# A change to a kernel

A Trainium2 kernel in raw Bass. Each change is traced through the code before it is run; then its result is given, and at the end why.

## The inputs

From the reference program:

~~~python
D_MODEL = 1024
BATCH = 1
SEQ = 256
DEPTH = 2
N_META = 16
D_CONV = 512
CONV_A_WIDTH = 3
DN_HEADS = 4
DN_HEAD_DIM = 128
DN_DIM = DN_HEADS * DN_HEAD_DIM
DN_CONV_WIDTH = 4
DN_CHUNK = 64
D_MIX = D_CONV + DN_DIM
IN_DIM = 3 * D_CONV + 4 * DN_DIM + 2 * DN_HEADS
SWA_HEADS = 16
SWA_KV_HEADS = 4
SWA_HEAD_DIM = 64
SWA_WINDOW = 128
SWA_BLOCK = 128
D_FF = 2816
FFN_CONV_WIDTH = 3
EPS = 1e-6
N_EVEN = (DEPTH + 1) // 2
N_ODD = DEPTH // 2
N_HEADS = 16
HEAD_DIM = D_MODEL // N_HEADS
D_FF_2 = 4 * D_MODEL
N_MIXERS = 2
N_A_LAYERS = (DEPTH + 1) // 2
N_B_LAYERS = DEPTH // 2
NUM_BUCKETS = 32
MAX_DISTANCE = 128
MOBA_BLOCK = 256
MOBA_TOPK = 3
MOBA_Q_CHUNK = 64
DSA_Q_LORA = 256
DSA_KV_LORA = 256
IDX_HEADS = 8
IDX_DIM = 64
DSA_TOPK_MAX = 256
DSA_Q_CHUNK = 128
DSA_IN_DIM = DSA_Q_LORA + DSA_KV_LORA + IDX_DIM + IDX_HEADS
NEG = -1e30
_drawn_inputs = setup_inputs
def setup_inputs(seed=0):
    out = dict(first_inputs(seed))
    for name, value in second_inputs(seed + 1).items():
        if name != "x":
            out[name + "_2"] = value
    return out
def setup_inputs(seed=0):
    import zlib
    import numpy as np
    out = dict(_drawn_inputs(seed))
    spreads = {}
    factors = {'swa_q_norm_w': 5.555,
     'swa_k_norm_w': 5.458,
     'swa_sinks': 8.0,
     'dsa_g_q_2': 3.002,
     'dsa_g_kv_2': 4.969}
    for name, (base, spread) in spreads.items():
        noise = np.random.default_rng([zlib.crc32(name.encode()), seed]).standard_normal(out[name].shape)
        drawn = base * np.exp(spread * noise) if base else spread * noise
        out[name] = __import__('jax').numpy.asarray(drawn.astype(out[name].dtype))
    for name, factor in factors.items():
        out[name] = (out[name] * factor).astype(out[name].dtype)
    return out
~~~

## The kernel

This version passes the check below. Parts that the changes do not touch are left out, as marked.

~~~python
from contextlib import ExitStack
import numpy as np
import concourse.bass as bass
from concourse import mybir
F32 = mybir.dt.float32
F32R = mybir.dt.float32r
ALU = mybir.AluOpType
ACT = mybir.ActivationFunctionType
AX_X = mybir.AxisListType.X
P = 128
D = 1024
KD = D // P
META = 16
SEQ = 256
# ... lines 15 to 22 left out
HEADS = 16
HD = 64
# ... lines 25 to 38 left out
RING = 4
BANKS = 4
AHEAD = 3
# ... lines 42 to 51 left out
    at, out = 0, {}
# ... lines 53 to 58 left out
class Linear:
    def __init__(self, name, tiles, chunks, per_tile, per_piece, piece0, tile0):
        self.name, self.tiles, self.chunks = name, tiles, chunks
        self.per_tile, self.per_piece = per_tile, per_piece
        self.piece0, self.tile0 = piece0, tile0
        self.pieces = tiles * per_tile // per_piece
        self.width = chunks * per_piece // per_tile * P
def plan():
    out, piece, tile = {}, 0, 0
    for name, tiles, chunks, per_tile, per_piece in LINEARS:
# ... lines 69 to 72 left out
LIN, NPIECES = plan()
WIDTHS = [lin.width for lin in LIN.values() for _ in range(lin.pieces)]
IN_UP = 3
def build(nc, x_t, weights, params_d, consts_d, rel_scratch, out_t, last=None, dump=None):
    ctx = ExitStack()
    with ctx:
        sems = {}
        def S(name):
            if name not in sems:
                sems[name] = ctx.enter_context(nc.semaphore(name))
            return sems[name]
# ... lines 84 to 87 left out
        def place(at, name, shape, dt=F32):
# ... lines 89 to 105 left out
        y_hi = sb("y_hi", [P, KD, T], F32R)
        y_lo = sb("y_lo", [P, KD, T], F32R)
        prm = sb("prm", [P, NPARAM])
        cst = sb("cst", [P, NCONST])
        rstd = sb("rstd", [P, T])
# ... lines 111 to 123 left out
        a_hi, at = place(u_at, "a_hi", [P, GATES, T], F32R)
        a_lo, _ = place(at, "a_lo", [P, GATES, T], F32R)
        m_hi, at = place(u_at, "m_hi", [P, DFF2 // P, SEQ], F32R)
# ... lines 127 to 142 left out
        bank = [ctx.enter_context(nc.psum_tensor(f"bank{i}", [P, 512], F32)) for i in range(8)]
        ident = C("ident")
# ... lines 145 to 149 left out
        evac_done = S("evac_done")
        x_hi_ready, x_lo_ready = S("x_hi_ready"), S("x_lo_ready")
        y_hi_ready, y_lo_ready = S("y_hi_ready"), S("y_lo_ready")
# ... lines 153 to 162 left out
        Y0 = {"mix_out": 0, "swa_out": 8, "moba_out": 16, "dsa_q": 24, "dsa_out": 28}
# ... lines 164 to 195 left out
        def act_round(act, g, i=0, step=RING):
            if g >= END_PIECE:
                return
            slot, turn = at_piece(g, i, step)
            act.wait_ge(landed[slot], 16 * (g // RING + 1) + i * (16 * step // RING))
            if g >= RING:
                act.wait_ge(piece_used, g - RING + 1 + i * step)
            nc.scalar.activation(w_hi[:, slot, 0:WIDTHS[g]], raw[:, slot, 0:WIDTHS[g]],
                                 ACT.Copy).then_inc(hi_ready, 1)
        def dve_rest(dve, g, i=0, step=RING):
            if g >= END_PIECE:
                return
            slot, _ = at_piece(g, i, step)
            dve.wait_ge(hi_ready, g + 1 + i * step)
            nc.vector.tensor_tensor(w_lo[:, slot, 0:WIDTHS[g]], raw[:, slot, 0:WIDTHS[g]],
                                    w_hi[:, slot, 0:WIDTHS[g]].bitcast(F32),
                                    ALU.subtract).then_inc(lo_ready, 1)
        def wait_tile(eng, lin, t, i=0, step=0):
            pieces = (t // lin.per_piece + 1) * lin.per_tile
            eng.wait_ge(piece_used, lin.piece0 + pieces + i * (step * lin.per_tile // lin.per_piece))
        def tile_bank(lin, t):
            if lin is LIN["mix_in"] and t >= A0_TILE:
                return bank[BANKS - 1]
            return bank[(lin.tile0 + t) % BANKS]
        def pe_tile(pe, lin, t, i=0, step=0, ready=None):
            a, n = cols(lin.name)
            out = tile_bank(lin, t)[:, 0:n]
            if lin.tile0 + t >= BANKS:
                pe.wait_ge(evac_done, lin.tile0 + t - BANKS + 1 + i * step)
            for q in range(lin.per_tile):
                g = lin.piece0 + t // lin.per_piece * lin.per_tile + q
                slot = g % RING
                pe.wait_ge(lo_ready, g + 1 + i * (step * lin.per_tile // lin.per_piece))
                k = lin.chunks // lin.per_tile
                for c in range(k):
                    w0 = (t % lin.per_piece * k + c) * P
                    whi, wlo = w_hi[:, slot, w0:w0 + P], w_lo[:, slot, w0:w0 + P]
                    chunk = q * k + c
                    if ready is not None:
                        ready(chunk)
                    xh, xl = inputs(lin.name, chunk)
                    end = chunk == lin.chunks - 1
                    nc.tensor.matmul(out, whi, xh, start=(chunk == 0), stop=False)
                    nc.tensor.matmul(out, whi, xl, start=False, stop=False)
                    mm = nc.tensor.matmul(out, wlo, xh, start=False, stop=end)
                if t % lin.per_piece == lin.per_piece - 1:
                    mm.then_inc(piece_used, 1)
# ... lines 243 to 248 left out
        def pe_linear(pe, name, tiles=None):
            lin = LIN[name]
            tiles = tiles or lin.tiles
            def ready(c):
                if name in NORMS:
                    pe.wait_ge(x_lo_ready, 8 * NORMS[name] + c + 1)
                elif name in A0:
                    pe.wait_ge(a_lo_ready, A0[name] + c + 1)
                elif name == "dsa_kv":
                    pe.wait_ge(y_lo_ready, Y0["dsa_q"] + 2 + c + 1)
                else:
                    pe.wait_ge(y_lo_ready, Y0[name] + c + 1)
            for t in range(min(4, tiles)):
                pe_tile(pe, lin, t, ready=ready if t == 0 else None)
                if name == "mix_in" and t == 2:
                    pe.wait_ge(loaded, 16)
                    nc.tensor.matmul(bank[7][0:HEADS, 0:VLEN],
                                     prm[0:BUCKETS, PARAM_AT["rel"][0]:PARAM_AT["rel"][0] + HEADS],
                                     C("onehot", BUCKETS), start=True, stop=True).then_inc(S("rel_done"), 1)
                if t == (2 if name == "mix_in" else 0) and name in NORMS:
                    norm_sum(pe, name)
            rounds = tiles // 4 - 1
            if lin.per_piece == 1 and rounds > 0:
                with pe.Fori(0, rounds) as i:
                    for t in range(4):
                        pe_tile(pe, lin, 4 + t, i, 4)
                rest = range(4 * (rounds + 1), tiles)
            else:
                rest = range(4, tiles)
            for t in rest:
                pe_tile(pe, lin, t)
        def act_std(act, name):
            k = NORMS[name]
            n = SEQ if name in SECOND or name == "final" else T
            act.wait_ge(ms_done, k + 1)
            nc.scalar.activation(std[:, 0:n], bank[4][:, 0:n], ACT.Sqrt, bias=eps[:, 0:1],
                                 scale=1.0 / D).then_inc(std_done, 1)
        def dve_rstd(dve, name):
            k = NORMS[name]
            n = SEQ if name in SECOND or name == "final" else T
            dve.wait_ge(std_done, k + 1)
            nc.vector.reciprocal(rstd[:, 0:n], std[:, 0:n]).then_inc(rstd_done, 1)
            dve.wait_ge(rstd_done, k + 1)
# ... lines 292 to 326 left out
        def dve_resid(dve, name):
# ... lines 328 to 330 left out
            for t in range(lin.tiles):
# ... lines 332 to 334 left out
                nc.vector.tensor_tensor(h[:, t, a:a + n], tile_bank(lin, t)[:, 0:n], h[:, t, a:a + n],
                                        ALU.add).then_inc(evac_done, 1)
# ... lines 337 to 340 left out
        def act_resid(act, name):
            lin = LIN[name]
            for t in range(lin.tiles):
                for q in range(lin.per_tile):
                    act_round(act, lin.piece0 + t * lin.per_tile + q + AHEAD)
                act.wait_ge(evac_done, lin.tile0 + t + 1)
                if RESID[name] != "final":
                    act_x_hi(act, RESID[name], t)
        def pool_resid(pool, name):
            lin = LIN[name]
            for t in range(lin.tiles):
                pool.wait_ge(evac_done, lin.tile0 + t + 1)
# ... lines 353 to 366 left out
        def dve_gated(dve, name):
# ... lines 368 to 370 left out
            def product(j, i):
                dve.wait_ge(S("silu_done"), p0 + j + 1 + 2 * i)
                dve.wait_ge(evac_done, lin.tile0 + 2 * j + 2 + 4 * i)
# ... lines 374 to 380 left out
            def slot_a(j, i):
# ... lines 382 to 387 left out
                nc.vector.tensor_tensor(gb[:, j % 2, IN_UP:], tile_bank(lin, 2 * j)[:, 0:T], rstd[:],
                                        ALU.mult).then_inc(evac_done, 1)
            def slot_b(j, i):
# ... lines 391 to 397 left out
                nc.vector.tensor_tensor(vr[:, j % 2, :], tile_bank(lin, 2 * j + 1)[:, 0:T], rstd[:],
                                        ALU.mult).then_inc(evac_done, 1)
# ... lines 400 to 408 left out
        def act_gated(act, name):
# ... lines 410 to 412 left out
            def high(j, i):
                act.wait_ge(a_ready, p0 + j + 1 + 2 * i)
                nc.scalar.activation(a_hi[:, j + 2 * i, :], av[:, j % 2, :],
                                     ACT.Copy).then_inc(a_hi_ready, 1)
# ... lines 417 to 422 left out
            def slot_b(j, i):
                act_round(act, lin.piece0 + 2 * j + 1 + AHEAD, i, 4)
                act.wait_ge(evac_done, lin.tile0 + 2 * j + 1 + 4 * i)
# ... lines 426 to 452 left out
        rr, at = place(where[y_lo.name] + 4 * T, "rr", [P, 512])
# ... lines 454 to 494 left out
        def dve_mix(dve, name):
# ... lines 496 to 507 left out
            def slot(t, i):
                def rest():
                    dve_rest(dve, lin.piece0 + t + AHEAD, i, 4)
                def read_out():
                    wait_tile(dve, lin, t, i, 4)
                    nc.vector.tensor_tensor(gb[:, t % 2, IN_UP:], tile_bank(lin, t)[:, 0:T], rstd[:],
                                            ALU.mult).then_inc(evac_done, 1)
# ... lines 515 to 522 left out
            def plain(t, dst, n=P):
                wait_tile(dve, lin, t)
                nc.vector.tensor_tensor(dst, tile_bank(lin, t)[0:n, 0:T], rstd[0:n, :],
                                        ALU.mult).then_inc(evac_done, 1)
            def side(k):
# ... lines 528 to 538 left out
                if part == 2:
# ... lines 540 to 546 left out
                    dve.wait_ge(evac_done, lin.tile0 + t + 1)
# ... lines 548 to 685 left out
        def y_low(dve, name, c, y, a=0, n=T):
            dve.wait_ge(y_hi_ready, Y0[name] + c + 1)
            nc.vector.tensor_tensor(y_lo[:, c, a:a + n], y, y_hi[:, c, a:a + n].bitcast(F32),
                                    ALU.subtract).then_inc(y_lo_ready, 1)
        def act_mix(act, name):
# ... lines 691 to 703 left out
            def tap3(t, i):
                act.wait_ge(evac_done, lin.tile0 + t + 1 + 4 * i)
# ... lines 706 to 709 left out
            def side(k):
# ... lines 711 to 713 left out
                if k < 4:
                    act.wait_ge(evac_done, lin.tile0 + t + 1)
# ... lines 716 to 731 left out
            act.wait_ge(evac_done, lin.tile0 + BA + 1)
            act_link(act, nc.scalar.activation(g1[0:4, :], braw[0:4, :], ACT.Abs,
                                               bias=prm_col("dt_bias", 0, 4)))
# ... lines 735 to 737 left out
            nc.scalar.activation(g2[0:4, :], g1[0:4, :], ACT.Ln, bias=1.0).then_inc(S("gates_act"), 1)
# ... lines 739 to 744 left out
            for hd in range(4):
                act.wait_ge(S("bc_done"), hd + 1)
                nc.scalar.activation(decb[:, hd, :], BC[hd][:, 0:T], ACT.Copy).then_inc(
# ... lines 748 to 774 left out
            for level, n in INVERSE:
# ... lines 776 to 778 left out
                dst = xm_of(n)[0:c, 0:w] if level == 1 else p_of(n)[0:c, 0:w]
                nc.scalar.activation(dst, INV_BANKS[n][0][0:c, 0:w], ACT.Copy).then_inc(p_ready[n], 1)
                if level <= 5 and n == (0 if level <= LEVELS[0] else 2):
                    side(7 + level)
            for n, (t0, c) in enumerate(CH):
                act.wait_ge(S("vn_done"), n + 1)
                nc.scalar.activation(vn[0:c, :], bank[1][0:c, :], ACT.Copy).then_inc(S("vn_ready"), 1)
                act.wait_ge(S("ot_done"), n + 1)
                nc.scalar.activation(oT[:, :, t0:t0 + c], bank[2][:, 0:4 * c].rearrange(
                    "p (h c) -> p h c", h=4), ACT.Copy).then_inc(S("o_ready"), 1)
# ... lines 789 to 798 left out
        def y_high(act, name, c, y, count, a=0, n=T):
            act.wait_ge(S("y_ready"), count)
            nc.scalar.activation(y_hi[:, c, a:a + n], y, ACT.Copy).then_inc(y_hi_ready, 1)
        def pool_mix(pool, name):
# ... lines 803 to 808 left out
            def glu(j):
                pool.wait_ge(evac_done, LIN[name].tile0 + A0_TILE + 3 * j + 2)
# ... lines 811 to 834 left out
        def pe_mix(pe, name):
            lin = LIN[name]
            pe_linear(pe, name, SIDE0)
            def side(k):
                if k >= 4:
                    pe.wait_ge(evac_done, lin.tile0 + SIDE0 + k)
# ... lines 841 to 850 left out
            for n, (t0, c) in enumerate(CH):
                tr = nc.tensor.transpose(bank[6][0:c, n * 36:(n + 1) * 36], ba[0:36, t0:t0 + c],
                                         ident[0:36, 0:36])
            tr.then_inc(S("cols_ps"), 1)
            for b in range(16):
# ... lines 856 to 863 left out
                rows = 36 if b < 8 else 8
# ... lines 865 to 879 left out
            for i, (x, n) in enumerate(ROWS):
# ... lines 881 to 883 left out
                for hd in range(4):
                    tr = nc.tensor.transpose(bank[4 - 4 * (i % 2)][0:c, hd * P:(hd + 1) * P],
                                             qkv[:, x + hd, t0:t0 + c], ident)
                tr.then_inc(S("rows_done"), 1)
# ... lines 888 to 977 left out
        def store_rounds(eng, lin, slot, rounds_static=1):
# ... lines 979 to 981 left out
            rounds = lin.tiles // 4 - rounds_static
# ... lines 983 to 986 left out
            for t in range(4 * (rounds_static + rounds), lin.tiles):
                slot(t, 0)
        def dve_store(dve, name, dst, scaled=0):
            lin = LIN[name]
            n = cols(name)[1]
            def slot(t, i):
                dve_rest(dve, lin.piece0 + t + AHEAD, i, 4)
                if t == 0:
                    dve_rstd(dve, name)
                wait_tile(dve, lin, t, i, 4)
                if t < scaled:
                    nc.vector.scalar_tensor_tensor(out=dst[:, t + 4 * i, :], in0=tile_bank(lin, t)[:, 0:n],
                                                   scalar=HD ** -0.5, in1=rstd[:, 0:n], op0=ALU.mult,
                                                   op1=ALU.mult).then_inc(evac_done, 1)
                else:
                    nc.vector.tensor_tensor(dst[:, t + 4 * i, :], tile_bank(lin, t)[:, 0:n],
                                            rstd[:, 0:n], ALU.mult).then_inc(evac_done, 1)
            store_rounds(dve, lin, slot, 2 if scaled else 1)
        def act_store(act, name, scaled=0):
            lin = LIN[name]
            def slot(t, i):
                act_round(act, lin.piece0 + t + AHEAD, i, 4)
                if t == 0:
                    act_std(act, name)
# ... lines 1011 to 1023 stand in the diff
                self.s = {k: S(f"att_{k}") for k, _ in signals}
                self.before = {k: attended.get(k, 0) for k, _ in signals}
                for k, per_head in signals:
# ... lines 1027 to 1046 stand in the diff
                    if u:
                        at.wait(pe, "pt", pt_count(at, u))
                    for ba_, cuts, base_ in ((4, at.cuts_a, 0), (5 if at.sink else 4, at.cuts_b,
                                                                0 if at.sink else 2 * P)):
                        for j, (c0, c, _) in enumerate(cuts):
# ... lines 1052 to 1064 stand in the diff
                            pe.wait_ge(S("meta_pt"), 1)
                        nc.tensor.matmul(ob[r, 0:META], at.v(u, 2, META), ptm[:, META * u:META * (u + 1)],
                                         start=True, stop=True)
                    for cuts, base_, q0 in ((at.cuts_b, 3 * P if at.sink else 2 * P, off),
                                            (at.cuts_a, 0, off + P)):
                        for j, (c0, c, chunk) in enumerate(cuts):
                            mm = nc.tensor.matmul(ob[r, q0:q0 + P], at.v(u, chunk, c),
                                                  at.pt[0:c, u % 2, base_ + j * P:base_ + (j + 1) * P],
                                                  start=(j == 0), stop=(j == len(cuts) - 1))
# ... lines 1074 to 1082 stand in the diff
                    if u >= 3:
                        at.wait(dve, "turned", u - 2)
                    at.wait(dve, "scores", u + 1)
                    if extra is not None:
                        extra(dve, u)
# ... lines 1088 to 1094 stand in the diff
                    sink = prm_col("sinks", u) if at.sink else GONE
                    nc.vector.tensor_scalar(at.st[:, u, 2:4], at.st[:, u, 0:2], sink, -1.0, ALU.max,
                                            ALU.mult).then_inc(s["negmax"], 1)
                u = step - 1
                if 0 <= u < HEADS:
                    at.wait(dve, "exp", (3 if at.sink else 2) * (u + 1))
                    den = at.st[:, u, 4:6]
                    if at.sink:
                        nc.vector.tensor_tensor(den, den, at.st[:, u, 6:8], ALU.add).then_inc(s["den"], 1)
                        at.wait(dve, "den", u + 1)
                    nc.vector.reciprocal(at.st[:, u, 8:10], den).then_inc(s["rec"], 1)
                    at.wait(dve, "rec", u + 1)
                    for x, (c0, w) in enumerate(((0, at.wa), (at.wa, at.wb))):
# ... lines 1108 to 1128 stand in the diff
                    for x, (c0, w) in enumerate(((0, at.wa), (at.wa, at.wb))):
                        nc.scalar.activation(at.sm[:, u % 3, c0:c0 + w], at.sm[:, u % 3, c0:c0 + w],
                                             ACT.Exp, bias=at.st[:, u, 2 + x:3 + x],
                                             accum_out=at.st[:, u, 4 + x:5 + x]).then_inc(s["exp"], 1)
# ... lines 1133 to 1138 stand in the diff
                    if at.sink:
                        copies = ((P, 0, 4, 0, 2 * P), (META, 2 * P, 4, 2 * P, P), (P, 3 * P, 5, 0, P),
# ... lines 1141 to 1156 stand in the diff
            ("hr20", [20, T]), ("smm", [META, 256]), ("ptm", [META, 256]), ("mst", [META, 4, HEADS])], u_at)
        swa = Attend(
            "swa", "swa_out", T, META + P,
            lambda u, r, g: qs[r, u // 2, META + P * g:META + P * (g + 1)],
            lambda u, r, g: qs[r, 8 + u // 8, 0:T] if g else qs[r, 8 + u // 8, 0:META + P],
            lambda u, chunk, c: vrow[0:c, chunk, (2 * (u // 8) + u % 2) * HD:(2 * (u // 8) + u % 2) * HD + HD],
            lambda u: C("swa1"), lambda u: C("swa0"),
            ((META, P, 0), (META + P, P, 1), (0, META, 2)),
            ((T + META, P, 0), (T, META, 2)), (sm_s, pt_s, st_s))
        def dve_swa(dve, name):
            sel_ins = nc.vector.tensor_copy(sel20[:].rearrange("p (a b) -> p a b", b=HD),
                                            ident[0:20, 0:20].unsqueeze(2).to_broadcast([20, 20, HD]))
            sel_ins.then_inc(S("sel_ready"), 1)
            nc.vector.tensor_scalar(small[:, 1:2], prm_col("q_norm"), HD ** -0.5, None,
                                    ALU.mult).then_inc(S("qw_ready"), 1)
            dve_store(dve, name, qs)
# ... lines 1173 to 1175 left out
            dve.wait_ge(evac_done, LIN[name].tile0 + 12)
# ... lines 1177 to 1181 left out
            m3 = smm[:].rearrange("p (u k) -> p u k", u=HEADS)
# ... lines 1183 to 1203 left out
        def act_swa(act, name):
            act_store(act, name)
            act.wait_ge(S("hn_sum"), 1)
            nc.scalar.activation(hs20[:], bank[5][0:20, 0:T], ACT.Sqrt, bias=eps[0:20, 0:1],
                                 scale=1.0 / HD).then_inc(S("hs_ready"), 1)
            for j, (t0, c) in enumerate(KEYS):
                act.wait_ge(S("vt_done"), j + 1)
                nc.scalar.activation(vrow[0:c, j, :], bank[5 + (j + 1) % 3][0:c, 0:256],
                                     ACT.Copy).then_inc(S("vrow_ready"), 1)
# ... lines 1213 to 1216 left out
        def pool_swa(pool, name):
            for f in range(10):
                pool.wait_ge(evac_done, LIN[name].tile0 + f + 1)
                nc.gpsimd.tensor_tensor(sqs[:, f, :], qs[:, f, :], qs[:, f, :],
                                        ALU.mult).then_inc(S("sqs_ready"), 1)
        def pe_swa(pe, name):
# ... lines 1223 to 1228 left out
            pe.wait_ge(evac_done, LIN[name].tile0 + 12)
            for j, (t0, c) in enumerate(KEYS):
                if j == 2:
                    pe.wait_ge(S("hs_ready"), 1)
                for f in range(2):
                    tr = nc.tensor.transpose(bank[5 + (j + 1) % 3][0:c, f * P:(f + 1) * P],
                                             qs[:, 10 + f, t0:t0 + c], ident)
                tr.then_inc(S("vt_done"), 1)
# ... lines 1237 to 1245 left out
            for u in range(HEADS):
                r = slice(HD * (u % 2), HD * (u % 2) + HD)
                t = u // 2
                mm = nc.tensor.matmul(bank[7 - u % 2][0:META, META * t:META * (t + 1)], qs[r, t, 0:META],
                                      qs[r, 8 + u // 8, 0:META], start=True, stop=True)
            mm.then_inc(S("meta_scores"), 1)
            def meta_turn(pe):
                pe.wait_ge(S("meta_p"), 1)
                for u in range(HEADS):
                    tr = nc.tensor.transpose(bank[7][0:META, 256 + META * u:256 + META * (u + 1)],
                                             smm[:, META * u:META * (u + 1)], ident[0:META, 0:META])
                tr.then_inc(S("meta_turned"), 1)
            att_pe(pe, swa, meta_turn)
        qm, vrow_m, bias_m, sm_m, pt_m, st_m = U([
# ... lines 1260 to 1272 stand in the diff
                          ).then_inc(S("bias_loaded"), 16)
        def value_rows(pe, src, first, sem):
            for b in range(4):
                for j in range(4):
                    f = 4 * (b % 2) + j
                    tr = nc.tensor.transpose(bank[4 + b][:, j * P:(j + 1) * P],
                                             src[:, first + f, P * (b // 2):P * (b // 2 + 1)], ident)
                tr.then_inc(S(sem), 1)
        def act_value_rows(act, dst, sem, ready):
            for b in range(4):
                act.wait_ge(S(sem), b + 1)
# ... lines 1284 to 1304 stand in the diff
            with eng.Fori(0, lin.tiles // 4 - 1) as i:
                for t in range(4, 8):
                    slot(t, i)
        def dve_mlp(dve, name):
            lin = LIN[name]
            def low(t, i):
                dve.wait_ge(a_hi_ready, ACT0[name] + t + 1 + 4 * i)
                nc.vector.tensor_tensor(m_lo[:, t + 4 * i, :], av[:, t % 2, 0:SEQ],
                                        m_hi[:, t + 4 * i, :].bitcast(F32),
                                        ALU.subtract).then_inc(a_lo_ready, 1)
            def slot(t, i):
                dve_rest(dve, lin.piece0 + t + AHEAD, i, 4)
                if t == 0:
                    dve_rstd(dve, name)
                wait_tile(dve, lin, t, i, 4)
                nc.vector.scalar_tensor_tensor(out=vr[:, t % 2, 0:SEQ], in0=tile_bank(lin, t)[:, 0:SEQ],
                                               scalar=0.0, in1=rstd[:, 0:SEQ], op0=ALU.max,
                                               op1=ALU.mult).then_inc(evac_done, 1)
# ... lines 1323 to 1325 left out
            low(lin.tiles - 1, 0)
        def act_mlp(act, name):
            lin = LIN[name]
            def slot(t, i):
                act_round(act, lin.piece0 + t + AHEAD, i, 4)
                if t == 0:
                    act_std(act, name)
                else:
                    squares(t - 1, i)
            def squares(t, i):
                act.wait_ge(evac_done, lin.tile0 + t + 1 + 4 * i)
# ... lines 1337 to 1347 left out
        hs2, after = place(u_at + 18 * SEQ + 4 * SEQ, "hs2", [2, SEQ])
# ... lines 1349 to 1361 left out
        def dve_dsa(dve, name):
# ... lines 1363 to 1366 left out
            dve.wait_ge(evac_done, lin.tile0 + 6)
            for f in range(4):
                dve.wait_ge(S("c_bc"), f // 2 + 1)
                nc.vector.scalar_tensor_tensor(
                    out=ds_[:, f, :], in0=ds_[:, f, :], scalar=prm_col("g_q" if f < 2 else "g_kv", f % 2),
                    in1=bank[5 + f // 2][:, 0:SEQ], op0=ALU.mult, op1=ALU.mult).then_inc(S("c_ready"), 1)
            for f in range(4):
                dve.wait_ge(y_hi_ready, Y0["dsa_q"] + f + 1)
                nc.vector.tensor_tensor(y_lo[:, f, META:T], ds_[:, f, :],
                                        y_hi[:, f, META:T].bitcast(F32), ALU.subtract).then_inc(y_lo_ready, 1)
            q = LIN["dsa_q"]
            for t in range(12):
# ... lines 1379 to 1381 left out
                nc.vector.tensor_scalar(qq[:, t, :], tile_bank(q, t)[:, 0:SEQ],
                                        HD ** -0.5 if t < 8 else 1.0, None,
                                        ALU.mult).then_inc(evac_done, 1)
# ... lines 1385 to 1400 left out
            for r in range(TOPK // 8):
                if r % 2 == 0:
                    dve_rest(dve, rest[r // 2])
                for x, (c0, w, _) in enumerate(groups):
# ... lines 1405 to 1408 left out
                    nc.vector.max(top8[:, 8 * x:8 * x + 8], score[:, c0:c0 + w]).then_inc(S("top8"), 1)
                for x, (c0, w, _) in enumerate(groups):
                    dve.wait_ge(S("top8"), 2 * r + 1 + x)
                    nc.vector.match_replace(score[:, c0:c0 + w], top8[:, 8 * x:8 * x + 8],
                                            score[:, c0:c0 + w], GONE).then_inc(S("taken"), 1)
# ... lines 1414 to 1419 left out
        def act_dsa(act, name):
# ... lines 1421 to 1426 left out
            for f in range(4):
                act.wait_ge(S("c_ready"), f + 1)
                nc.scalar.activation(y_hi[:, f, META:T], ds_[:, f, :], ACT.Copy).then_inc(y_hi_ready, 1)
# ... lines 1430 to 1439 left out
            act.wait_ge(evac_done, kvl.tile0)
            for t in range(16):
# ... lines 1442 to 1444 left out
                nc.scalar.activation(kv[:, t, :], tile_bank(kvl, t)[:, 0:SEQ], ACT.Copy).then_inc(evac_done, 1)
            act_value_rows(act, vrow_d, "dv_turned", "dv_ready")
            att_act(act, dsa)
        def pool_dsa(pool, name):
            lin = LIN[name]
            for f in range(4):
                pool.wait_ge(evac_done, lin.tile0 + f + 1)
# ... lines 1452 to 1455 left out
            for u in range(HEADS):
                if u >= 2:
                    dsa.wait(pool, "max", 2 * (u - 2) + 2)
# ... lines 1459 to 1462 left out
        def pe_dsa(pe, name):
# ... lines 1464 to 1474 left out
            pe.wait_ge(evac_done, LIN[name].tile0 + 6)
            for g in range(2):
                tr = nc.tensor.transpose(bank[4][:, 8 * g:8 * (g + 1)], ds_[0:8, 5, P * g:P * (g + 1)],
                                         ident[0:8, 0:8])
            tr.then_inc(S("w_turned"), 1)
            pe_linear(pe, "dsa_q")
            pe.wait_ge(evac_done, LIN["dsa_kv"].tile0)
            pe.wait_ge(S("w_ready"), 1)
            pe.wait_ge(S("c_ready"), 4)
            for hd in range(8):
# ... lines 1485 to 1487 left out
                bk = bank[4 + hd % 4]
# ... lines 1489 to 1493 left out
            pe.wait_ge(evac_done, LIN["dsa_kv"].tile0 + 16)
# ... lines 1495 to 1524 left out
        def dump_at(sp):
            sp.wait_ge(S("rel_stored"), 16)
            if last in RESID:
                sp.wait_ge(evac_done, LIN[last].tile0 + LIN[last].tiles)
                sp.dma_start(dump.rearrange("p (a b) -> p a b", a=KD)[:, :, :], h[:]).then_inc(out_done, 16)
                sp.wait_ge(out_done, 16)
        @block.sync
        def _(sp):
            def load(lin, g, i=0):
# ... lines 1534 to 1536 left out
                sp.dma_start(raw[:, slot, 0:lin.width],
                             weights[lin.name][g - lin.piece0 + i * RING]).then_inc(landed[slot], 16)
# ... lines 1539 to 1564 left out
            if last is None:
# ... lines 1566 to 1568 left out
                sp.wait_ge(out_done, 16 * KD)
# ... lines 1570 to 1650 left out
def blocks(w, name):
    lin = LIN[name]
    t = w.reshape(lin.chunks, P, lin.tiles, P).transpose(2, 1, 0, 3)
    if lin.per_tile > 1:
        k = lin.chunks // lin.per_tile
        t = t.reshape(lin.tiles, P, lin.per_tile, k, P).transpose(0, 2, 1, 3, 4)
    if lin.per_piece > 1:
        t = t.reshape(lin.tiles // lin.per_piece, lin.per_piece, P, lin.chunks, P).transpose(0, 2, 1, 3, 4)
    return np.ascontiguousarray(t.reshape(lin.pieces, P, lin.width))
def by_column(v):
    v = v.reshape(-1, P)
    return v.T
SWA_ORDER = [h for t in range(8) for h in (t // 4 * 8 + t % 4, t // 4 * 8 + 4 + t % 4)]
def lay_out(a):
    w = a["mix_w_in"][0]
    sizes = [512, 512, 512, 1536, 512, 4, 4]
    at = [sum(sizes[:i]) for i in range(len(sizes) + 1)]
    gate_in, gate_out, a_h, qkv_w, z_w, beta_w, alpha_w = (w[:, at[i]:at[i + 1]] for i in range(7))
    rates = np.zeros((D, P), np.float32)
    rates[:, 0:4] = alpha_w
    rates[:, 32:36] = beta_w
    parts = [qkv_w, rates, z_w]
    for j in range(4):
        s = slice(j * P, (j + 1) * P)
        parts += [gate_in[:, s], a_h[:, s], gate_out[:, s]]
    mats = {"mix_in": np.concatenate(parts, 1), "mix_out": a["mix_w_out"][0]}
    for n in range(2):
        up = a["ffn_w_up"][n].reshape(D, 2, GATES, P).transpose(0, 2, 1, 3)
        mats[f"up{n}"] = up.reshape(D, 2 * DFF)
        mats[f"down{n}"] = a["ffn_w_down"][n]
        mats[f"mlp_up{n}"] = a["mlp_w_up_2"][n]
        mats[f"mlp_down{n}"] = a["mlp_w_down_2"][n]
# ... lines 1683 to 1689 stand in the diff
    heads_w[:, 0:8] = w[:, 576:584]
    mats["dsa_in"] = np.concatenate([w[:, 0:512], w[:, 512:576], w[:, 512:576], heads_w], 1)
    mats["dsa_q"] = np.concatenate([a["dsa_w_uq_2"][0], a["dsa_w_qi_2"][0]], 1)
    uk = a["dsa_w_uk_2"][0].transpose(2, 0, 1).reshape(2 * P, D)
    uv = a["dsa_w_uv_2"][0].transpose(1, 0, 2).reshape(2 * P, D)
    mats["dsa_kv"] = np.concatenate([uk, uv], 1)
    mats["dsa_out"] = a["dsa_w_o_2"][0]
    weights = {name: blocks(mats[name], name) for name in LIN}
    prm = np.zeros((P, NPARAM), np.float32)
    def put(name, value):
        at, n = PARAM_AT[name]
        prm[:value.shape[0], at:at + n] = value.reshape(value.shape[0], n)
# ... lines 1702 to 1708 left out
    put("sinks", np.broadcast_to(a["swa_sinks"][0][SWA_ORDER][None, :], (P, HEADS)))
# ... lines 1710 to 1740 left out
~~~

## The check

Each version is built for the chip and then run in the instruction-level simulator with its race detector on. The run must end, and the outputs must be finite and agree with the reference within bounds. A version can fail by a data race, a semaphore race, a deadlock, NaN or inf, wrong values, a read of memory that it has not written, or a refusal by the build. The simulator fills memory that was never written with NaN and refuses most reads of bytes that still belong to an earlier tile. The race detector takes semaphore waits and drains, with what follows from them, as order. Queue order serves between TensorE's matmuls and transposes, except in the row-tile case below; on another engine it does not order a compute instruction's write after an earlier compute instruction's read, whatever the distance. It also counts as data races, when nothing orders them, two engines on one PSUM bank and 32-partition quadrant, reads included; two matmuls from different row tiles of one tiling mode into one bank and quadrant; and two Pool instructions in which different Q7 cores both read or both write the same 16 partitions, the cores being counted from each operand's start partition. A wait on an engine's compute instruction covers its earlier compute instructions. Most reads of SBUF or PSUM bytes last written under another tensor's name are refused, padding included.

## Change 1, to the kernel above

~~~diff
--- before.py
+++ after.py
@@ -1011,13 +1011,17 @@
             store_rounds(act, lin, slot, 2 if scaled else 1)
         attended = {}
         class Attend:
-            def __init__(self, name, y, wa, wb, q, k, v, bias_a, bias_b, cuts_a, cuts_b, tiles):
+            def __init__(self, name, y, wa, wb, q, k, v, bias_a, bias_b, cuts_a, cuts_b, tiles,
+                         sides=None):
                 self.name, self.y, self.wa, self.wb = name, y, wa, wb
                 self.q, self.k, self.v = q, k, v
                 self.bias_a, self.bias_b = bias_a, bias_b
                 self.cuts_a, self.cuts_b = cuts_a, cuts_b
                 self.sm, self.pt, self.st = tiles
                 self.sink = name == "swa"
+                self.sides = sides or {}
+                self.score_banks = (bank[5], bank[7]) if sides else tuple(bank[0:4])
+                self.out_banks = (bank[6],) if sides else (bank[6], bank[7])
                 signals = (("scores", 1), ("max", 2), ("negmax", 1), ("exp", 3 if self.sink else 2),
                            ("den", 1 if self.sink else 0), ("rec", 1), ("p", 2), ("turned", 1),
                            ("pt", 4 if self.sink else 1), ("o", 1))
@@ -1027,20 +1031,32 @@
                     attended[k] = self.before[k] + per_head * HEADS
             def wait(self, eng, signal, n):
                 eng.wait_ge(self.s[signal], self.before[signal] + n)
-        def att_pe(pe, at, before=None):
+            def score_bank(self, u):
+                return self.score_banks[u % len(self.score_banks)]
+            def out_bank(self, t):
+                return self.out_banks[t % len(self.out_banks)]
+        def att_pe(pe, at, before=None, tile=None, rows=None):
             s = at.s
+            nb, no = len(at.score_banks), len(at.out_banks)
             for step in range(HEADS + 3):
                 u = step
                 if u < HEADS:
-                    if u >= 4:
-                        at.wait(pe, "max", 2 * (u - 4) + 2)
+                    if u >= nb:
+                        at.wait(pe, "max", 2 * (u - nb) + 2)
+                    if at.sides and u % 2 == 0:
+                        pe.wait_ge(evac_done, LIN["moba_in"].tile0 + 3 * (u // 2) + 2)
                     r = slice(HD * (u % 2), HD * (u % 2) + HD)
-                    nc.tensor.matmul(bank[u % 4][:, 0:at.wa], at.q(u, r, 1), at.k(u, r, 1),
+                    nc.tensor.matmul(at.score_bank(u)[:, 0:at.wa], at.q(u, r, 1), at.k(u, r, 1),
                                      start=True, stop=True)
-                    nc.tensor.matmul(bank[u % 4][:, at.wa:at.wa + at.wb], at.q(u, r, 0), at.k(u, r, 0),
+                    nc.tensor.matmul(at.score_bank(u)[:, at.wa:at.wa + at.wb], at.q(u, r, 0), at.k(u, r, 0),
                                      start=True, stop=True).then_inc(s["scores"], 1)
                 if before is not None and step == 1:
                     before(pe)
+                sides = list(at.sides.get(step, ()))
+                if sides:
+                    tile(sides.pop(0))
+                if rows is not None and u % 2 == 1 and u < HEADS:
+                    rows(u // 2)
                 u = step - 2
                 if 0 <= u < HEADS:
                     at.wait(pe, "p", 2 * u + 2)
@@ -1052,13 +1068,17 @@
                             tr = nc.tensor.transpose(bank[ba_][0:c, base_ + j * P:base_ + (j + 1) * P],
                                                      at.sm[:, u % 3, c0:c0 + c], ident)
                     tr.then_inc(s["turned"], 1)
+                for t in sides:
+                    tile(t)
                 u = step - 3
                 if 0 <= u < HEADS:
                     r = slice(HD * (u % 2), HD * (u % 2) + HD)
-                    ob = bank[6 + u // 2 % 2]
+                    ob = at.out_bank(u // 2)
                     at.wait(pe, "pt", pt_count(at, u + 1))
-                    if u % 2 == 0 and u >= 4:
-                        pe.wait_ge(y_lo_ready, Y0[at.y] + u // 2 - 1)
+                    if u % 2 == 0 and u >= 2 * no:
+                        pe.wait_ge(y_lo_ready, Y0[at.y] + u // 2 + 1 - no)
+                    if rows is not None:
+                        pe.wait_ge(S("mv_ready"), min(u // 2 + 2, HEADS // 2))
                     off = META if at.sink else 0
                     if at.sink:
                         if u == 0:
@@ -1074,9 +1094,8 @@
                     mm.then_inc(s["o"], 1)
         def pt_count(at, heads):
             return heads * (4 if at.sink else 1)
-        def att_dve(dve, at, rests=(), extra=None):
+        def att_dve(dve, at, extra=None, tile=None):
             s = at.s
-            rests = list(rests)
             for step in range(HEADS + 5):
                 u = step
                 if u < HEADS:
@@ -1088,7 +1107,7 @@
                     for x, (c0, w, bias) in enumerate(((0, at.wa, at.bias_a(u)),
                                                        (at.wa, at.wb, at.bias_b(u)))):
                         nc.vector.tensor_tensor_reduce(
-                            out=at.sm[:, u % 3, c0:c0 + w], in0=bank[u % 4][:, c0:c0 + w], in1=bias,
+                            out=at.sm[:, u % 3, c0:c0 + w], in0=at.score_bank(u)[:, c0:c0 + w], in1=bias,
                             scale=1.0, scalar=GONE, op0=ALU.add, op1=ALU.max,
                             accum_out=at.st[:, u, x:x + 1]).then_inc(s["max"], 1)
                     at.wait(dve, "max", 2 * u + 2)
@@ -1108,21 +1127,27 @@
                         nc.vector.tensor_scalar(at.sm[:, u % 3, c0:c0 + w], at.sm[:, u % 3, c0:c0 + w],
                                                 at.st[:, u, 8 + x:9 + x], None,
                                                 ALU.mult).then_inc(s["p"], 1)
-                u = step - 5
+                u = step - (4 if at.sides else 5)
                 if u > 0 and u % 2 == 1:
                     o_low(dve, at, u // 2)
+                for t in at.sides.get(step, ()):
+                    tile(t)
         def o_cols(at):
             return (0, T) if at.sink else (META, SEQ)
         def o_low(dve, at, t):
             a, n = o_cols(at)
             c = Y0[at.y] + t
             dve.wait_ge(y_hi_ready, c + 1)
-            nc.vector.tensor_tensor(y_lo[:, t, a:a + n], bank[6 + t % 2][:, 0:n],
+            nc.vector.tensor_tensor(y_lo[:, t, a:a + n], at.out_bank(t)[:, 0:n],
                                     y_hi[:, t, a:a + n].bitcast(F32), ALU.subtract).then_inc(y_lo_ready, 1)
-        def att_act(act, at):
+        def att_act(act, at, tile=None, rows=None):
             s = at.s
             a, n = o_cols(at)
-            for step in range(HEADS + 4):
+            for step in range(HEADS + 4 + (1 if at.sides else 0)):
+                sides = list(at.sides.get(step, ()))
+                u = step - 4
+                if at.sides and u > 0 and u % 2 == 1:
+                    o_high(act, at, u // 2)
                 u = step
                 if u < HEADS:
                     at.wait(act, "negmax", u + 1)
@@ -1133,6 +1158,10 @@
                     if at.sink:
                         nc.scalar.activation(at.st[:, u, 6:8], at.st[:, u, 2:4], ACT.Exp,
                                              bias=prm_col("sinks", u)).then_inc(s["exp"], 1)
+                if sides:
+                    tile(sides.pop(0))
+                if rows is not None and u % 2 == 1 and u < HEADS:
+                    rows(u // 2)
                 u = step - 2
                 if 0 <= u < HEADS:
                     at.wait(act, "turned", u + 1)
@@ -1141,16 +1170,18 @@
                                   (META, 4 * P, 5, P, P))
                     else:
                         copies = ((P, 0, 4, 0, 3 * P),)
-                    for rows, dst, bk, src, w in copies:
-                        nc.scalar.activation(at.pt[0:rows, u % 2, dst:dst + w], bank[bk][0:rows, src:src + w],
+                    for keys, dst, bk, src, w in copies:
+                        nc.scalar.activation(at.pt[0:keys, u % 2, dst:dst + w], bank[bk][0:keys, src:src + w],
                                              ACT.Copy).then_inc(s["pt"], 1)
+                for t in sides:
+                    tile(t)
                 u = step - 3
-                if u > 0 and u % 2 == 1:
+                if not at.sides and u > 0 and u % 2 == 1:
                     o_high(act, at, u // 2)
         def o_high(act, at, t):
             a, n = o_cols(at)
             at.wait(act, "o", 2 * t + 2)
-            nc.scalar.activation(y_hi[:, t, a:a + n], bank[6 + t % 2][:, 0:n], ACT.Copy).then_inc(y_hi_ready, 1)
+            nc.scalar.activation(y_hi[:, t, a:a + n], at.out_bank(t)[:, 0:n], ACT.Copy).then_inc(y_hi_ready, 1)
         qs, sqs, vrow, sm_s, pt_s, st_s, sel20, hs20, hr20, smm, ptm, mst = U([
             ("qs", [P, 12, T]), ("sqs", [P, 10, T]), ("vrow", [P, 3, 256]), ("sm_s", [P, 3, 416]),
             ("pt_s", [P, 2, 640]), ("st_s", [P, HEADS, 10]), ("sel20", [20, 20 * HD]), ("hs20", [20, T]),
@@ -1260,13 +1291,17 @@
             ("qm", [P, 24, SEQ]), ("vrow_m", [P, 2, D]), ("bias_m", [P, HEADS, 2 * P]),
             ("sm_m", [P, 3, 3 * P]), ("pt_m", [P, 2, 3 * P]), ("st_m", [P, HEADS, 10])], u_at)
         CUTS_A, CUTS_B = ((0, P, 0), (P, P, 1)), ((2 * P, P, 0),)
+        MOBA_SIDES = {}
+        for pair in range(1, HEADS // 2):
+            MOBA_SIDES[2 * pair - 2] = (3 * pair, 3 * pair + 1)
+            MOBA_SIDES[2 * pair - 1] = (3 * pair + 2,)
         moba = Attend(
             "moba", "moba_out", 2 * P, P,
             lambda u, r, g: qm[r, u // 2, P * g:P * (g + 1)],
             lambda u, r, g: qm[r, 8 + u // 2, 0:P * (g + 1)],
             lambda u, chunk, c: vrow_m[:, chunk, u * HD:(u + 1) * HD],
             lambda u: bias_m[:, u, :], lambda u: bias_m[:, u, P:2 * P], CUTS_A, CUTS_B,
-            (sm_m, pt_m, st_m))
+            (sm_m, pt_m, st_m), MOBA_SIDES)
         def load_bias(act, dst):
             act.dma_start(dst[:], bass.AP(rel_scratch.tensor, P - 1,
                                           [[VLEN - 1, P], [P * VLEN, HEADS], [1, 2 * P]])
@@ -1284,21 +1319,51 @@
                 nc.scalar.activation(dst[:, b // 2, 512 * (b % 2):512 * (b % 2 + 1)], bank[4 + b][:],
                                      ACT.Copy).then_inc(S(ready), 1)
         def dve_moba(dve, name):
-            dve_store(dve, name, qm, 8)
+            lin = LIN[name]
+            def tile(t):
+                wait_tile(dve, lin, t)
+                dst, n = qm[:, 8 * (t % 3) + t // 3, :], SEQ
+                if t % 3 == 0:
+                    nc.vector.scalar_tensor_tensor(out=dst, in0=tile_bank(lin, t)[:, 0:n],
+                                                   scalar=HD ** -0.5, in1=rstd[:, 0:n], op0=ALU.mult,
+                                                   op1=ALU.mult).then_inc(evac_done, 1)
+                else:
+                    nc.vector.tensor_tensor(dst, tile_bank(lin, t)[:, 0:n], rstd[:, 0:n],
+                                            ALU.mult).then_inc(evac_done, 1)
+                dve_rest(dve, lin.piece0 + t + AHEAD)
+            dve_rstd(dve, name)
+            for t in range(3):
+                tile(t)
             dve.wait_ge(S("bias_loaded"), 16)
-            att_dve(dve, moba)
+            att_dve(dve, moba, tile=tile)
         def act_moba(act, name):
             act.wait_ge(S("rel_stored"), 16)
             load_bias(act, bias_m)
-            act_store(act, name, 8)
-            act_value_rows(act, vrow_m, "mv_turned", "mv_ready")
-            att_act(act, moba)
+            lin = LIN[name]
+            def tile(t):
+                act_round(act, lin.piece0 + t + AHEAD)
+            def rows(pair):
+                act.wait_ge(S("mv_turned"), pair + 1)
+                nc.scalar.activation(vrow_m[:, :, pair * P:(pair + 1) * P],
+                                     bank[6][:, SEQ:2 * SEQ].rearrange("p (c k) -> p c k", c=2),
+                                     ACT.Copy).then_inc(S("mv_ready"), 1)
+            tile(0)
+            act_std(act, name)
+            tile(1)
+            tile(2)
+            att_act(act, moba, tile, rows)
         def pe_moba(pe, name):
-            pe_linear(pe, name)
-            pe.wait_ge(evac_done, LIN[name].tile0 + 24)
-            value_rows(pe, qm, 16, "mv_turned")
-            pe.wait_ge(S("mv_ready"), 4)
-            att_pe(pe, moba)
+            lin = LIN[name]
+            def rows(pair):
+                pe.wait_ge(evac_done, lin.tile0 + 3 * pair + 3)
+                if pair >= 2:
+                    pe.wait_ge(y_lo_ready, Y0["moba_out"] + pair - 1)
+                for c in range(2):
+                    tr = nc.tensor.transpose(bank[6][:, SEQ + c * P:SEQ + (c + 1) * P],
+                                             qm[:, 16 + pair, c * P:(c + 1) * P], ident)
+                tr.then_inc(S("mv_turned"), 1)
+            pe_linear(pe, name, 3)
+            att_pe(pe, moba, tile=lambda t: pe_tile(pe, lin, t), rows=rows)
         def mlp_rounds(eng, lin, slot):
             for t in range(4):
                 slot(t, 0)
@@ -1683,7 +1748,8 @@
     wq = a["swa_wq"][0].reshape(D, HEADS, HD)[:, SWA_ORDER].reshape(D, D)
     mats["swa_in"] = np.concatenate([wq, a["swa_wk"][0], a["swa_wv"][0]], 1)
     mats["swa_out"] = a["swa_wo"][0].reshape(HEADS, HD, D)[SWA_ORDER].reshape(D, D)
-    mats["moba_in"] = a["moba_w_qkv_2"][0]
+    qkv_w = a["moba_w_qkv_2"][0].reshape(D, 3, KD, P).transpose(0, 2, 1, 3)
+    mats["moba_in"] = qkv_w.reshape(D, 3 * D)
     mats["moba_out"] = a["moba_w_o_2"][0]
     w = a["dsa_w_in_2"][0]
     heads_w = np.zeros((D, P), np.float32)
~~~

### Trace

1. The diff, hunk by hunk.
 - `Attend` gains `sides`, `score_banks` (bank 5 and 7 for moba) and `out_banks` (bank 6 only).
 - `att_pe` uses those banks, adds an `evac_done` wait on even heads, and interleaves projection tiles and `rows`. The output waits gain `mv_ready`.
 - `att_dve` loses `rests`, reads `score_bank(u)`, runs `o_low` at step-4 and calls `tile`.
 - `att_act` gets one more step, moves `o_high` to the front of the step, and calls `tile` and `rows`. The loop name `rows` becomes `keys`.
 - `MOBA_SIDES` schedules tiles 3 to 23 on steps 0 to 13.
 - `dve_moba`, `act_moba` and `pe_moba` are rewritten. Value rows go through bank 6 columns 256:512 into `vrow_m`.
 - `lay_out` reorders the `moba_in` columns.

2. Weight order. `reshape(D, 3, KD, P).transpose(0, 2, 1, 3)` puts q, k, v of pair p at tiles 3p, 3p+1, 3p+2. `qm[:, 8 * (t % 3) + t // 3, :]` stores tile 4 at 8+1=9 and tile 23 at 16+7=23. Only `t % 3 == 0` is scaled, which is q. The layout agrees.

3. Sides. Pair 1 gives `[0] = (3, 4)`, `[1] = (5,)`; pair 2 gives `[2] = (6, 7)`, `[3] = (8,)`; pair 7 gives `[12] = (21, 22)`, `[13] = (23,)`. With tiles 0 to 2 up front, all 24 appear once and in order on PE, ACT and DVE. The rounding runs AHEAD=3: ACT `tile(5)` rounds piece 8, and DVE `tile(5)` makes its low half.

4. Do the interleaved queues lock? PE step 0 issues scores(0) after `tile0 + 2`, then tile 3, whose piece ACT rounded in `tile(0)`. ACT `tile(4)` rounds piece 7 after `piece_used` reaches tile 3. DVE step 0 ends with tiles 3 and 4. At step 5, PE `rows(2)` wants `y_lo_ready` for output 0. `o_low(0)` runs in DVE step 5, after max(5), whose scores PE already issued in step 5. `o_high(0)` opens ACT step 5 and wants o=2 from PE step 4, which wants pt=2 from ACT step 3. No cycle here. The last `o_high` is at step 19 of 21, and the last `o_low` is at step 19 of 21.

5. Score banks. scores(u) waits `max` 2*(u-2)+2, so DVE has finished with head u-2 in that bank. Heads u and u-2 share parity, so one bank always sees the same 64-row tile, 5 for even and 7 for odd. The row-tile rule in the Trainium skill's PSUM page is therefore not met by these matmuls.

6. Output side of bank 6. First head of pair 1 is u=2, step 5: `Y0 + u // 2 + 1 - no` = Y0+1, so `o_low(0)` is done, and it followed `o_high(0)` through `y_hi_ready`. For pair 7, u=14: Y0+7, output 6 read. That closes the output reuse.

7. Row copies against output matmuls. ACT reads bank 6 columns 256:512 while PE writes columns 0:256 of the same bank. At step 3, u=0 waits `mv_ready` 2; at step 5, u=2 waits 3; at step 17, u=14 waits min(9, 8)=8. At step 2*pair+1 the pair's rows are written first, and the output then waits for mv_ready = pair+1. So every copy issued so far is finished before an output matmul.

8. Row transposes against the previous row copy. `rows(pair)` writes the same 256:512 each time. Its waits are `evac_done` at `tile0 + 3 * pair + 3` and, only `if pair >= 2`, `y_lo_ready`. For pair 2 at step 5 the PE queue has already waited mv_ready 2 at step 3, so copy(1) is finished. For pair 7 at step 15, u=10 at step 13 waited mv_ready 7, so copy(6) is finished. Pair 1, at step 3, comes before the first `mv_ready` wait, since that wait stands later in step 3. What else orders copy(0) before it?

9. PE waits between `rows(0)` (step 1) and `rows(1)` (step 3), the lower `evac_done` counts of tiles 6 and 7 left out, with what each reaches on ACT:
 - Step 2 scores(2): `max` 2 and `evac_done` tile0+5 (tile 4, DVE step 0). They reach nothing late on ACT.
 - Step 2 tiles 6 and 7: low halves of pieces 6 and 7, from ACT `tile(3)` and `tile(4)`, ACT step 0.
 - Step 2 transposes of head 0: `p` 2, from DVE step 1, which waits exp 2, ACT step 0. `if u:` skips the pt wait for u=0.
 - Step 3 scores(3): `max` 4, DVE step 1.
 - Step 3 tile 8: `lo_ready` for piece 8, from the end of DVE step 1, which waits `hi_ready` for piece 8, from ACT `tile(5)` in ACT step 1. Also `evac_done` tile0+5.
 - `rows(1)`: `evac_done` tile0+6, DVE tile 5, DVE step 1.

10. In ACT step 1 the order is exp(1), then `tile(sides.pop(0))` = tile(5), then `rows(0)`. The latest ACT instruction reached is the rounding of piece 8, immediately before copy(0). A wait on an engine's compute instruction covers its earlier compute instructions, not the next one. So nothing makes PE wait for copy(0): `bank[6][:, SEQ:2 * SEQ]` is still being read by ACT, as far as any order goes, when `rows(1)` overwrites it. The PSUM page of the Trainium skill adds that two engines in one bank and quadrant at once collide, reads included; here even the bytes are the same.

11. Could DVE step 2 enter the chain? It would have to be reached by something PE waits on before `rows(1)`. Evacuation of tile 6 (`tile0 + 7`) and max(2) both lie there, but PE waits for neither by then: tile 8 needs only tile0+5 and scores(3) only head 1. The gap holds. Timing favours the copy, since tile 8's 24 matmuls lie between, but timing is no order.

12. Remaining places. Bank 4: `act_std` reads the norm sum before rstd, and the first transposes wait `p`, which follows rstd on DVE. `vrow_m` is written before the output reads it, by the `mv_ready` counts of step 7. The strided copy `"p (c k) -> p c k"` has matching shapes [128, 2, 128]. The 256-column row area and 256-column output fit the 512-column bank.

13. Weighing. Layout, tile schedule, score banks, output reuse and the later row pairs are ordered. The exception is pair 1, whose transposes have no wait reaching the ACT copy of pair 0. That lack of order holds on every schedule, and the detector goes by semaphores, so a data race on bank 6 is forecast as the first failure.

Verdict before the run: it fails with a data race (chance of passing: 8 in 100).

### Result

The version failed with a data race.

~~~text
PsumBankConflict: PSUM bank conflict (core 0): PE WRITE(bank6) and the earlier Activation READ(bank6) both use PSUM bank 6, partitions 0-31, and nothing orders them: the earlier instruction is Activation instruction #605 and engine PE is only synchronized with Activation instructions through #604.
Prior Instruction I-1986 : ACT Activation wait:S[mv_turned]>=1 out=[dt.float32@vrow_m_125_set:[[2048, 128], [1024, 2], [1, 128]]] in=[dt.float32@bank6_set+256:[[512, 128], [1, 256]], 0, 1, 0] func=ActivationFunctionType.Copy  update:S[mv_ready]++1
Current Instruction I-9598 :  PE Matmult wait:S[evac_done]>=167 out=[dt.float32@bank6_set+256:[[512, 128], [1, 128]]] in=[dt.float32@cst_58_set:[[2919, 128], [1, 128]], dt.float32@qm_124_set+4352:[[6144, 128], [1, 128]]] start_tensor_calc=True stop_tensor_calc=True is_transpose=True tile_size=(128, 128) tile_position=(0, 0) 
~~~

## Trying a fix

Step 10 of the trace found this fault. Activation #605 is the copy in `rows(0)`, whose read of bank 6 meets the first transpose of PE's `rows(1)`, held only by `evac_done` 167. PE is ordered through #604, the rounding of piece 8.

~~~diff
--- before.py
+++ after.py
@@ -1357,4 +1357,6 @@
             def rows(pair):
                 pe.wait_ge(evac_done, lin.tile0 + 3 * pair + 3)
+                if pair:
+                    pe.wait_ge(S("mv_ready"), pair)
                 if pair >= 2:
                     pe.wait_ge(y_lo_ready, Y0["moba_out"] + pair - 1)
~~~

Before PE `rows(1)`, `mv_ready` 1 now proves that copy(0) has left bank 6. That copy needs only `mv_turned` 1 and pieces already available, so no wait cycle arises. Later pairs' counts were already reached two steps earlier by the output waits. The third increment follows `rows(2)`, so the counts stay ordered. The remaining risk is a fault hidden behind this early one, in the later bank 6 reuse or the hand-over to left-out code. Chance of passing: 85 in 100.

The patched version passed the check.

The run confirms that `rows(1)` is ordered behind copy(0) and that no hidden fault shows; the patched version was not run on a chip. The patch cures the fault and keeps the interleaving; for pairs from 2 on its wait repeats order already there.

The forecast's "needs only `mv_turned` 1 and pieces already available" is false: in the ACT queue the copy also follows exp(1), which waits `negmax` 2. PE step 1 has already issued scores(1), so no cycle arises.

## Why change 1 failed

The deciding rule is the check's: two engines in one PSUM bank and quadrant need an order, reads included. Before the change `value_rows` used `bank[4 + b]`, each bank once, and `pe.wait_ge(S("mv_ready"), 4)` stood before `att_pe`, so no row transpose of `pe_moba` followed a row copy of `act_moba` in its bank.

The Trainium skill's PSUM page adds that the hardware does not arbitrate. On a chip the overlap would be harmful, but tile 8's 24 matmuls lie between, so whether it would occur is not known from these runs.

The trace in hindsight. The forecast of the trace was right. Steps 8 to 10 decided it, and they hold. Step 4's tile and step numbers, step 6's thresholds Y0+1 and Y0+7, step 7's `mv_ready` values 2, 3 and 8, and step 9's evacuation counts hold when recounted. The pass of the patched version settles for the simulator the doubts on weight order, deadlock, the score banks and output reuse in steps 2 to 6. Step 1 leaves out that the added waits, the earlier `o_low`, the extra step of `att_act` and the moved `o_high` apply only to `moba`, through `at.sides` and `rows`. The trace named no second fault, and none appeared. The gap itself shows in printed lines.

To carry over. When a stage is split into rounds that reuse one PSUM area, trace the first reuse by itself: check that some wait before the second write in queue order reaches the earlier read, directly or through other engines. A wait later in the same step does not order that write.
